# A change to a kernel

A Trainium2 kernel in raw Bass. Each change is traced through the code before it is run; then its result is given, and at the end why.

## The inputs

From the reference program:

~~~python
D_MODEL = 1024
BATCH = 1
SEQ = 256
DEPTH = 2
GRID_W = 64
CTX_LEN = 256
HEAD_DIM = 64
ROPE_BASE = 10000.0
EPS = 1e-6
NEG_INF = -1e30
ATTN_SCALE = HEAD_DIM ** -0.5
Q_BLOCK = 128
CHUNK = 128
A_GROUPS = 4
A_GROUP_DIM = 128
A_WIDTH = A_GROUPS * A_GROUP_DIM
B_HEADS = 4
B_QK_WIDTH = 2 * B_HEADS * HEAD_DIM
B_V_DIM = 2 * HEAD_DIM
B_V_WIDTH = B_HEADS * B_V_DIM
KV_START = 2 * A_WIDTH + B_QK_WIDTH
EVEN_IN = 2 * A_WIDTH + 2 * B_QK_WIDTH + B_V_WIDTH
EVEN_OUT = A_WIDTH + B_V_WIDTH
C_HEADS = 16
C_KV_HEADS = 4
C_GROUP = C_HEADS // C_KV_HEADS
WINDOW = 128
C_Q_WIDTH = C_HEADS * HEAD_DIM
C_KV_WIDTH = C_KV_HEADS * HEAD_DIM
C_IN = C_Q_WIDTH + 2 * C_KV_WIDTH
FFN_HIDDEN = ((8 * D_MODEL + 3 * 256 - 1) // (3 * 256)) * 256
N_EVEN = (DEPTH + 1) // 2
N_ODD = DEPTH // 2
CHUNK_2 = 64
SWA_HEADS = 8
SWA_KV_HEADS = 2
SWA_GROUP = SWA_HEADS // SWA_KV_HEADS
SWA_WINDOW = 128
SWA_WIN_CHUNKS = (SWA_WINDOW + CHUNK_2 - 1) // CHUNK_2
RWKV_HEADS = 4
RWKV_W_RANK = 64
def setup_inputs(seed=0):
    out = dict(first_inputs(seed))
    for name, value in second_inputs(seed + 1).items():
        if name != "x":
            out[name + "_2"] = value
    return out
def setup_inputs(seed=0):
    import zlib
    import numpy as np
    out = dict(_drawn_inputs(seed))
    spreads = {}
    factors = {'norm1_g': 4.962,
     'norm2_g': 4.889,
     'sgu_b': 2.839,
     'diff_lq1': 8.0,
     'diff_lk1': 2.965,
     'diff_lq2': 2.913,
     'diff_subln_g': 6.918,
     'odd_sink': 8.0,
     'swa_sinks_2': 8.0,
     'rwkv_w_up_2': 4.546,
     'rwkv_a0_2': 8.0,
     'rwkv_k_k_2': 6.424,
     'rwkv_k_a_2': 4.824,
     'rwkv_gn_g_2': 5.117,
     'rwkv_gn_b_2': 8.0,
     'gate_bias_2': 4.828,
     'router_b_2': 5.618}
    for name, (base, spread) in spreads.items():
        noise = np.random.default_rng([zlib.crc32(name.encode()), seed]).standard_normal(out[name].shape)
        drawn = base * np.exp(spread * noise) if base else spread * noise
        out[name] = __import__('jax').numpy.asarray(drawn.astype(out[name].dtype))
    for name, factor in factors.items():
        out[name] = (out[name] * factor).astype(out[name].dtype)
    return out
~~~

## The kernel

This version passes the check below. Parts that the changes do not touch are left out, as marked.

~~~python
from contextlib import ExitStack
from itertools import product
import numpy as np
import concourse.bass as bass
from concourse import mybir
F32 = mybir.dt.float32
F32R = mybir.dt.float32r
U32 = mybir.dt.uint32
ALU = mybir.AluOpType
ACT = mybir.ActivationFunctionType
AX_X = mybir.AxisListType.X
P = 128
D = 1024
KD = D // P
T = 256
TC = 256
TT = T + TC
# ... lines 18 to 24 left out
TILES = [(k, rank, 1 if kind is HALF else n, kind) for k, (rank, kinds) in enumerate(ROUNDS) for n, kind in enumerate(kinds)]
# ... lines 26 to 37 left out
AHEAD = 4
# ... lines 39 to 64 left out
    at, out = 0, {}
# ... lines 66 to 69 left out
PO, NPAR = offsets(PARAM_COLS)
CO, NCON = offsets(CONST_COLS)
# ... lines 72 to 77 left out
def constants():
# ... lines 79 to 88 left out
    half = j % 32 < 16
# ... lines 90 to 112 left out
    low = (r // 2 == c64 // 2) & (r > c64)
    high = (r // 2 == c64 // 2) & (r < c64)
    put("inv0", -low.astype(np.float32))
    put("inv0t", -high.astype(np.float32))
# ... lines 117 to 121 left out
    return c
GROUP = 4
ADA_GROUPS = 24
ADA_FIRST = 4
# ... lines 126 to 132 stand in the diff
MERGED = 8
LEVEL_GATES = 4
LEVELS_OPEN = 2 * KD - 3
SCAN_OPEN, SCAN_FIRST, SCAN_NEXT, SCAN_MID = (4, 4), 0, 1, 2
TAIL_GATES = (5, 6, 21)
STEPS = 16
def mixer_fill():
# ... lines 140 to 144 left out
    gate(sum(SWA_OPEN) + STEPS // 2 * PAIR_FILL + sum(SWA_TAIL))
# ... lines 146 to 150 left out
    gate(FOX_OPEN + STEPS // 2 * PAIR_FILL + sum(FOX_TAIL))
# ... lines 152 to 162 left out
    gate(sum(SCAN_OPEN) + SCAN_FIRST + 3 * SCAN_NEXT + 4 * SCAN_MID + sum(TAIL_GATES))
    branch(KD)
    assert sum(n for kind, n in order if kind == "gate") == len(PAIRS) * KD
    assert sum(n for kind, n in order if kind == "branch") == len(PAIRS)
# ... lines 167 to 183 left out
    def tiles(name, idx, cols, k=KD, row=0, width=P):
# ... lines 185 to 189 left out
        for kk in range(KD):
# ... lines 191 to 196 left out
        for kk in range(KD):
# ... lines 198 to 200 left out
        for kk in range(KD):
# ... lines 202 to 224 left out
    for half in range(2):
# ... lines 226 to 234 left out
    for half in range(2):
# ... lines 236 to 242 left out
        for kk in range(KD):
# ... lines 244 to 246 left out
        for kk in range(KD):
# ... lines 248 to 278 left out
def build(nc, stream, experts, params, consts, xin, final_rows, out):
    with ExitStack() as ctx:
        def sb(name, *shape, dt=F32):
            return ctx.enter_context(nc.sbuf_tensor(name, [P, *shape], dt))
        def sem(name):
            return ctx.enter_context(nc.semaphore(name))
# ... lines 285 to 288 left out
        with ExitStack() as weighing:
            weighing.enter_context(nc.sbuf_tensor("under_slots", [P, (RING + 2 * SPLIT) * CHUNK * P], F32))
            YEH = weighing.enter_context(nc.sbuf_tensor("YEH", [P, 2, D], F32R))
            YEL = weighing.enter_context(nc.sbuf_tensor("YEL", [P, 2, D], F32R))
        with ExitStack() as late:
            late.enter_context(nc.sbuf_tensor("under_late", [P, (RING + 2 * SPLIT) * CHUNK * P + KD * TT + NPAR + CO["rot"][0]], F32))
# ... lines 295 to 297 left out
        with ExitStack() as rounding:
            rounding.enter_context(nc.sbuf_tensor("under_rounded", [P, (RING + 2 * SPLIT) * CHUNK * P], F32))
            XR = rounding.enter_context(nc.sbuf_tensor("XR", [P, KD, TT], F32R))
        with ExitStack() as spare:
            spare.enter_context(nc.sbuf_tensor("under_x_low_more", [P, (RING + 2 * SPLIT) * CHUNK * P + KD * TT + X_MORE_AT], F32))
            X_LOW_MORE = spare.enter_context(nc.sbuf_tensor("X_LOW_MORE", [P, KD - X_LOW_TILES, T], F32R))
        with ExitStack() as second:
            second.enter_context(nc.sbuf_tensor("under_x_low", [P, (RING + 2 * SPLIT) * CHUNK * P + KD * TT + NPAR + X_LOW_AT], F32))
# ... lines 306 to 315 left out
        with ExitStack() as feed_forward:
            def ffb(name, *shape, dt=F32):
                return feed_forward.enter_context(nc.sbuf_tensor(name, [P, *shape], dt))
# ... lines 319 to 322 left out
        with ExitStack() as projecting:
            PH = projecting.enter_context(nc.sbuf_tensor("PH", [P, KD, TT], F32R))
            projecting.enter_context(nc.sbuf_tensor("gap0", [P, 4096], F32))
            CL = projecting.enter_context(nc.sbuf_tensor("CL", [P, KD, TT], F32R))
            CH1 = projecting.enter_context(nc.sbuf_tensor("CH1", [P, KD, T], F32R))
            PL = projecting.enter_context(nc.sbuf_tensor("PL", [P, KD, TT], F32R))
        with ExitStack() as routing:
            def rtb(name, *shape, dt=F32):
                return routing.enter_context(nc.sbuf_tensor(name, [P, *shape], dt))
            WHE, WLE = rtb("WHE", PAIR_SPLIT, 2 * CHUNK * P, dt=F32R), rtb("WLE", PAIR_SPLIT, 2 * CHUNK * P, dt=F32R)
            XTH, XTL = rtb("XTH", 2, D, dt=F32R), rtb("XTL", 2, D, dt=F32R)
            rtb("apart_xe", 48)
            XEH, XEL = rtb("XEH", KD, 2, P, dt=F32R), rtb("XEL", KD, 2, P, dt=F32R)
            rtb("apart_he", 16)
            HEH, HEL = rtb("HEH", 2, FH, P, dt=F32R), rtb("HEL", 2, FH, P, dt=F32R)
# ... lines 338 to 349 left out
        with ExitStack() as ending:
            ending.enter_context(nc.sbuf_tensor("under_tokens", [P, 2 * KD * TT], F32))
# ... lines 352 to 355 left out
        PHN, PLN, CLN = narrow(PH), narrow(PL), narrow(CL)
        EARLY_HI, EARLY_LO = (buffer[:, :, NARROW:NARROW + T + 2] for buffer in (AH, AL))
        SHIFT_COL, GAIN_COL = T, T + 1
        A = sb("A", KD, TT)
        S = sb("S", SCR)
        bank = [ctx.enter_context(nc.psum_tensor(f"bank{i}", [P, 512], F32)) for i in range(8)]
        NORM, ADA = bank[6], bank[7]
        FIRST_NORM = bank[5]
# ... lines 364 to 371 stand in the diff
            return par[:, lo + a:(hi if b is None else lo + b)]
        def cn(name, a=0, b=None):
            lo, hi = CO[name]
            return con[:, lo + a:(hi if b is None else lo + b)]
# ... lines 376 to 384 left out
        def small(at, n):
            return smalls[:, at:at + n]
# ... lines 387 to 407 left out
        ident, sel8 = cn("ident"), cn("sel8").rearrange("p (e c) -> p e c", e=8)
        SQM = view(18432 - 4096, KD, TT)
# ... lines 410 to 412 left out
        ET = view(AT + 3072, 2, 512)
        mx, nm, sm, es, rc, r2 = (small(4 * n, 4) for n in range(6))
        nsink = small(24, 32)
# ... lines 416 to 421 stand in the diff
        VT = view(14336, 4, TT)
        ST6 = view(AT, 16, 6)
        MV2 = view(AT + 96, 16, 2)
# ... lines 425 to 520 left out
        ada_row, ada_copied = sem("ada_row"), sem("ada_copied")
# ... lines 522 to 530 left out
        at_s, at_m, at_e, at_n = sem("att_scores"), sem("att_max"), sem("att_exp"), sem("att_normed")
        at_t, at_tv, at_o, at_out = sem("att_turned"), sem("att_turned_copy"), sem("att_pv"), sem("att_out")
        lam_sum, lam_exp = sem("lam_sum"), sem("lam_exp")
        gelu_v, v_var, v_root, v_normed = sem("gelu_v"), sem("v_var"), sem("v_root"), sem("v_normed")
        ready = sem("ready")
        gate_mm, gate_kept, gate_used = sem("gate_mm"), sem("gate_kept"), sem("gate_used")
# ... lines 537 to 543 stand in the diff
        router_kept = sem("router_kept")
        router_clear = sem("router_clear")
        route_mm, route_tables, slot_kept = sem("route_mm"), sem("route_tables"), sem("slot_kept")
        mask_ready, ranked, ranks_ready = sem("mask_ready"), sem("ranked"), sem("ranks_ready")
# ... lines 548 to 562 left out
        def unit(q, k, nk, mask, sink, vals, dst, last=True, bias=None, half=None):
            return dict(q=q, k=k, nk=nk, mask=mask, sink=sink, vals=vals, dst=dst, last=last, bias=bias, half=half)
        def units_even():
            us = []
            for h in range(4):
                for half in range(2):
                    k0 = half * T
                    for qt in range(2):
                        q0 = half * T + qt * P
                        for s in range(2):
                            b = s * HD
                            us.append(unit(Q0[b:b + HD, h, q0:q0 + P], K0[b:b + HD, h, k0:TT], TT - k0, None, None,
                                           [VV[:, t, h * P:(h + 1) * P] for t in range(2 * half, 4)],
                                           CAT0[:, 4 + h, q0:q0 + P], last=s == 1))
# ... lines 577 to 626 left out
        def _(sp):
# ... lines 628 to 632 left out
            def gate_fetched(g):
                if g in (0, PREP_ENDS[0], PREP_ENDS[1]):
                    sp.wait_ge(h_hi, PREP_PLACES[(0, PREP_ENDS[0], PREP_ENDS[1]).index(g)][4])
# ... lines 636 to 711 left out
        def _(pe):
# ... lines 713 to 742 left out
            def split_tile(o, hi, lo, k, fresh=False, hidden=False):
                for kk in range(k):
                    if fresh:
# ... lines 746 to 749 left out
                    c = slice(n % CHUNK * P, (n % CHUNK + 1) * P)
# ... lines 751 to 756 left out
                        ins.then_inc(split_begun, 1)
                    read_signal(pe.matmul(o, wh, lo(kk), start=False, stop=False))
                    ins = pe.matmul(o, wl, hi(kk), start=False, stop=kk == k - 1)
# ... lines 760 to 768 stand in the diff
                    pe.wait_ge(w_taken, s - st["gated"] + 1)
                    for t, (o, tt) in enumerate(zip(units, tts)):
                        wh, wl = (W[:, s % SPLIT, t * P:(t + 1) * P] for W in (WH, WL))
                        ins = pe.matmul(o, wh, hi(kk, tt), start=kk == 0, stop=False)
                        if t == 0:
                            ins.then_inc(split_begun, 1)
                        read_signal(pe.matmul(o, wh, lo(kk, tt), start=False, stop=False))
                        ins = pe.matmul(o, wl, hi(kk, tt), start=False, stop=kk == KD - 1)
                        if kk == KD - 1:
                            ins.then_inc(gemm_done, 1)
                    st["n"] += CHUNK
                    st["s"] += 1
            def early_group(ni):
                width = T if early_shift(ni) is None else T + 2
                units = [unit_begin()[:, 0:width] for _ in range(GROUP)]
                for kk in range(KD):
# ... lines 785 to 787 left out
                    for t, o in enumerate(units):
                        wh, wl = (W[:, s % SPLIT, t * P:(t + 1) * P] for W in (WH, WL))
                        hi, lo = EARLY_HI[:, kk, 0:width], early_lo_of(ni)[:, kk, 0:width]
# ... lines 791 to 793 left out
                        read_signal(pe.matmul(o, wh, lo, start=False, stop=False))
# ... lines 795 to 800 left out
                for tile_ in range(GROUP, EARLY_TILES):
                    early_tile(ni, unit_begin()[:, 0:width], width, tile_ == EARLY_TILES - 1)
            def early_tile(ni, o, width, last):
                for kk in range(KD):
# ... lines 805 to 810 left out
                    hi, lo = EARLY_HI[:, kk, 0:width], early_lo_of(ni)[:, kk, 0:width]
# ... lines 812 to 814 left out
                    read_signal(pe.matmul(o, wh, lo, start=False, stop=False))
                    ins = pe.matmul(o, wl, hi, start=False, stop=kk == KD - 1)
                    if last and kk < KD - 1:
# ... lines 818 to 840 left out
            def projection_group(*tts, apart=False):
                hi, lo = (PHN, PLN) if apart else (PH, PL)
                split_group(tts, lambda kk, tt: hi[:, kk, 0:tt], lambda kk, tt: lo[:, kk, 0:tt])
                st["alo"] += KD
            def projection(tt, m=P, fresh=False, apart=False):
                hi, lo = (PHN, PLN) if apart else (PH, PL)
# ... lines 847 to 854 stand in the diff
                norm_end(ni, tt)
            def split_tok_tiles(tiles, n, apart=False):
                hi, lo = (PHN, PLN) if apart else (PH, PL)
                units = [unit_begin()[:, 0:n * P] for _ in range(tiles)]
                for kk in range(KD):
# ... lines 860 to 864 left out
                    for t, o in enumerate(units):
                        tok = slice(t * P, (t + 1) * P)
# ... lines 867 to 869 left out
                        pe.matmul(o, lo[:, kk, tok], wh, start=False, stop=False)
# ... lines 871 to 879 left out
            def ada_quad(rows, g, h):
                lo, hi = next(b for b in ADA_BATCHES if b[0] <= g < b[1])
                gi, last = g - lo, g == hi - 1
                for q in range(4):
# ... lines 884 to 887 left out
                    ins = pe.matmul(rows[32 * q:32 * q + 8, :], cs[:, at:at + 8], w, start=gi == 0 and h == 0,
                                    stop=last and h == 1)
                    if kk < KD - 1 or not last:
# ... lines 891 to 894 left out
            def ada_turn(row):
                b = st["ada"]
                lo, hi = ADA_BATCHES[b]
                pe.wait_ge(ada_copied, b + 1)
# ... lines 899 to 955 left out
            def attention(us, kind, early, late=None):
# ... lines 957 to 976 left out
                for p in range(pairs + 2):
# ... lines 978 to 980 left out
                    if 1 <= p <= pairs:
                        if kind != "odd":
                            pe.wait_ge(at_n, a0 + 2 * p)
                            if p >= 2:
                                pe.wait_ge(at_tv, t0 + p - 1)
                        for s in (2 * p - 2, 2 * p - 1):
# ... lines 987 to 989 left out
                            if kind == "odd":
                                pe.wait_ge(at_n, a0 + s + 1)
# ... lines 992 to 1044 left out
            def branches(n):
                for p in range(st["p"], st["p"] + n):
                    i, j = PAIRS[p]
                    chunk, at, last = branch_place(st["layer"], p)
# ... lines 1049 to 1144 left out
            def back_to_tokens(k, halves=(0, 1)):
                for half in halves:
                    for i, _, kind in sides(k):
                        pe.wait_ge(e_yl, down_count(k, half, i))
                        for t in range(2):
                            o, last = bank[4 + 2 * half + t], i == len(TILES) - 1
# ... lines 1151 to 1201 left out
            def token_unit(k, p, q, kks):
                s, w = split_pair(p) % PAIR_SPLIT, 2 * unit_width(q)
                for kk in kks:
                    if k == 0 and q == 0:
                        pe.wait_ge(t_xl, kk + 1)
                    hi, lo = token_rows(XEH, kk), token_rows(XEL, kk)
# ... lines 1208 to 1247 left out
            def expert_round(k):
                hosted = HOSTED.get(k)
                for r in range(TILE_PAIRS):
                    p = TILE_PAIRS * k + r
                    q = min(r // 4, UNITS - 1)
                    if r == 0:
# ... lines 1254 to 1259 left out
                        if HALF in ROUNDS[k][1]:
                            pe.wait_ge(e_xb, sum(HALF in kinds for _, kinds in ROUNDS[:k + 1]))
# ... lines 1262 to 1313 left out
            def ffn_part(tt, ni=None, early=None):
# ... lines 1315 to 1319 left out
                for f in range(FH):
                    if f >= 2 if early is None else f >= EARLY_TILES // 2:
                        for half in range(2):
                            split_tile(unit_begin()[:, 0:tt], lambda kk: ah[:, kk, 0:tt], lambda kk: al[:, kk, 0:tt], KD,
                                       fresh=early is not None and f == EARLY_TILES // 2 and half == 0)
# ... lines 1325 to 1348 left out
            for j in range(GROUP, 12):
                projection(TT)
                pe.wait_ge(gemm_free, tile_unit(j - GROUP) + 1)
# ... lines 1352 to 1355 left out
            for t in range(4):
                b = unit_begin()
                for g in range(4):
                    mm(b[:, g * P:(g + 1) * P], VG[:, t, g * P:(g + 1) * P], pr("sgu_w", g * P, (g + 1) * P),
# ... lines 1360 to 1372 stand in the diff
            def ada_early(p):
                ada_slot(2 * p)
            def ada_late(p):
                ada_slot(2 * p + 1)
            def ada_odd(t):
# ... lines 1378 to 1380 left out
                if i == 8:
                    pe.wait_ge(ada_copied, len(ADA_BATCHES) - 1)
                ada_quad(ROWS_ODD, ADA_EVEN + i // 2, i % 2)
            def ada_odd_early(p):
# ... lines 1385 to 1401 stand in the diff
            for j in range(GROUP, 10 + GROUP):
                if j < 10:
                    projection(T)
                pe.wait_ge(gemm_free, u_q + tile_unit(j - GROUP) + 1)
                dup_unit(cn("rot"), kq_tile(j - GROUP)[:, 0:T], T)
# ... lines 1407 to 1412 left out
            pe.wait_ge(ada_copied, len(ADA_BATCHES))
# ... lines 1414 to 1416 left out
            out_projection(CH1, CLN, T, 3)
            ffn(2, T, 4, early=3)
            for l in range(2):
                early_group(4 + 2 * l)
                for j in range(EARLY_TILES, 22):
                    projection(T, fresh=j == EARLY_TILES, apart=True)
# ... lines 1423 to 1579 left out
        def _(act):
            st = dict(u=0, a=0, t=0, g=0, tmp=0, c=0, h=0, ada=0, p=0, pair=0, early=0)
            def f(o, i, fn, **kw):
                return nc.scalar.activation(o, i, fn, **kw)
            def copy_rows(rows, row):
                act.wait_ge(ada_row, st["ada"] + 1)
                f(row[:, :], rows[:, :], ACT.Copy).then_inc(ada_copied, 1)
# ... lines 1587 to 1601 left out
            def early_norm(ni, high, bias, eps, begin, limits):
# ... lines 1603 to 1624 left out
                for j in range(KD):
# ... lines 1626 to 1630 left out
                    if bias is None:
                        f(high[:, j, 0:T], X[:, j, 0:T], ACT.Copy).then_inc(n_a, 1)
                    else:
                        f(high[:, j, 0:T], SQ[:, j, 0:T], ACT.Identity, bias=bias(j, 0)).then_inc(n_a, 1)
# ... lines 1635 to 1637 left out
            def norm_root(ni, tt, eps):
                act.wait_ge(n_mm, ni + 1)
                if early_root(ni):
                    f(token_root[:, 0:tt // P], NORM[:, 0:tt // P], ACT.Sqrt, bias=eps).then_inc(n_root, 1)
                    return
                f(RS[:, 0:tt], (NORM if ni else FIRST_NORM)[:, 0:tt], ACT.Sqrt, bias=eps).then_inc(n_root, 1)
# ... lines 1644 to 1656 left out
            def x_written(ni, bias):
                for j in range(KD):
                    act.wait_ge(n_x, KD * ni + j + 1)
                    f(X[:, j, 0:T], SQ[:, j, 0:T], ACT.Identity, bias=bias(j, 0)).then_inc(n_out, 1)
                    if ni == 7:
                        f(token_rows(XEH, j), SQ[:, j, 0:T], ACT.Identity, bias=bias(j, 0)).then_inc(t_xh, 1)
            def attention(us, kind, gates_at=None):
# ... lines 1664 to 1677 left out
                for s in range(len(us)):
                    u, a, p = us[s], a0 + s, s // 2
                    act.wait_ge(at_m, a + 1)
                    if s >= 4:
                        if us[s - 4]["last"]:
                            act.wait_ge(at_t, t0 + (s - 3 if kind == "odd" else p - 1))
                        else:
                            act.wait_ge(at_n, a - 2)
                    src = bank[s % 4][:, 0:u["nk"]] if u["mask"] is None else SM[:, a % 2, 0:u["nk"]]
                    c = slice(a % 4, a % 4 + 1)
                    ins = f(E[:, a % 4, 0:u["nk"]], src, ACT.Exp, bias=nm[:, c], scale=SCALE, accum_out=sm[:, c])
                    if u["sink"] is not None:
                        ins = f(es[:, c], SINK(u["sink"]), ACT.Exp, bias=nm[:, c])
# ... lines 1691 to 1700 left out
                    if kind == "even":
                        if s == 3:
                            f(PH[:, 0:4, :], CAT0[:, 0:4, :], ACT.Copy).then_inc(a_hi, 1)
                        if s % 12 == 11:
# ... lines 1705 to 1714 stand in the diff
                if kind == "odd":
                    copy_rows(ROWS_ODD, ROWM1)
                if kind == "even":
# ... lines 1718 to 1723 left out
            def diff_part(n):
                return n // 2, slice(n % 2 * T, (n % 2 + 1) * T)
            def diff_square(n):
# ... lines 1727 to 1736 stand in the diff
                f(PH[:, 4 + h, cols], CAT0[:, 4 + h, cols], ACT.Copy).then_inc(a_hi, 1)
            def gates(l, n):
                for p in range(st["p"], st["p"] + n):
# ... lines 1740 to 1744 left out
                    f(gate_slot(p), bank[6 + g % 2][:, 0:T], ACT.Tanh, scale=0.5,
                      bias=pr(f"gate_b_{l}", i * KD + j, i * KD + j + 1)).then_inc(gate_kept, 1)
# ... lines 1747 to 1761 left out
            def project_limits(k):
                return [PROJ_START[k] + max(KD, 2 * (j + 1)) + AHEAD for j in range(KD)]
            def down_limits(c0):
                return [c0 + down_chunks(j) + AHEAD for j in range(KD)]
            def ffn_part(c0, tt, last, between, early):
                u0 = st["u"]
                for q in range(FH):
                    u = u0 + 2 * q
                    high_to(c0 + gate_chunks(q) + AHEAD)
                    if early and q < EARLY_TILES // 2:
                        high_to(c0 + gate_chunks(EARLY_TILES // 2) + AHEAD + q + 1)
                    if early and q < EARLY_TILES // 2:
                        act.wait_ge(early_gate, st["early"] + q + 1)
                        f(TMP[:, q % 2, 0:T], TMP[:, q % 2, 0:T], ACT.Silu, bias=shifts_of[:, 4 * q:4 * q + 1]).then_inc(act_tmp, 1)
# ... lines 1776 to 1878 left out
            def experts():
# ... lines 1880 to 1884 left out
                f(small(160, 1), pr("eps6"), ACT.Sqrt)
                for t in range(2):
                    act.wait_ge(z_var, t + 1)
                    f(ROOT[:, t:t + 1], MOMENTS[:, t, 1:2], ACT.Sqrt, bias=pr("eps5_scaled")).then_inc(z_root, 1)
# ... lines 1889 to 1893 left out
            f(small(160, 1), pr("eps6"), ACT.Sqrt)
# ... lines 1895 to 1897 left out
            norm_root(0, TT, pr("eps6"))
            copy_rows(ROWS_EVEN, ROWM)
            st["c"] = PROJ_START[0]
            high_to(PROJ_START[0] + AHEAD)
            norm_written(0, TT, PH, norm_sh(0, 0))
# ... lines 1903 to 1912 left out
            f(VRS, VRS, ACT.Sqrt, bias=pr("eps6")).then_inc(v_root, 1)
            act.wait_ge(lam_sum, 1)
            f(lam[:, 2:4], lam[:, 0:2], ACT.Exp).then_inc(lam_exp, 1)
            st["u"] = 20
# ... lines 1917 to 1926 stand in the diff
            tail = ffn(0, 2, TT)
            parts_stored(0)
            norm(2, TT, PH, norm_sh(1, 0), pr("eps6"), **tail)
# ... lines 1930 to 1934 left out
            high_to(PROJ_START[3] + AHEAD)
# ... lines 1936 to 1938 left out
            early_norm(3, AHN, norm_sh(1, 1), pr("eps6"), begin=st["u"], limits=project_limits(3))
# ... lines 1940 to 1942 left out
            early_norm(4, PHN, None, pr("eps6"), **tail)
            for l in range(2):
# ... lines 1945 to 1953 left out
                f(FC[0:4, 3, :], FC[0:4, 3, :], ACT.Ln, bias=1.0).then_inc(fox_ln, 1)
# ... lines 1955 to 1964 left out
                f(KNORM, KNORM, ACT.Sqrt).then_inc(rw_given, 1)
# ... lines 1966 to 1974 left out
                f(YS, YS, ACT.Sqrt, bias=pr("epsgn")).then_inc(rw_given, 1)
# ... lines 1976 to 1986 left out
                def between(q):
                    if q == 1:
                        x_written(5, lambda j, s: pr("ln1b_0", j, j + 1))
# ... lines 1990 to 1998 left out
        def _(dve):
            V = nc.vector
            st = dict(u=0, a=0, g=0, tmp=0, chain=0, c=0, h=0, p=0, pair=0)
            def link(ins):
                st["chain"] += 1
                ins.then_inc(dve_chain, 1)
                dve.wait_ge(dve_chain, st["chain"])
# ... lines 2006 to 2016 left out
            def mark(semaphore, before=None):
# ... lines 2018 to 2021 left out
                V.memset(small(140 + slot, 1), 0.0).then_inc(semaphore, 1)
# ... lines 2023 to 2157 left out
            def projections(k, outs, limit, ni=None, tt=T, taken=0):
                end, done = PROJ_START[k] + taken, 0
                st["c"] = max(st["c"], end)
                for d, chunks, put in outs:
                    end += chunks
                    low_to(min(PROJ_START[k] + limit, end + AHEAD))
# ... lines 2164 to 2175 left out
            def input_low(high, low, src, n0):
                for j in range(KD):
                    dve.wait_ge(a_hi, n0 + j + 1)
                    V.tensor_tensor(low[:, j, 0:T], src[:, j, 0:T], high[:, j, 0:T].bitcast(F32),
                                    ALU.subtract).then_inc(a_lo, 1)
            def grouped(j):
                return KD if j == 0 else 0 if j < GROUP else 2
            def tok(dsts, chunks):
                return [(d, chunks if i == 0 else 0, None) for i, d in enumerate(dsts)]
            def rope(q, j):
                b = take()[:, 0:T]
                dve.wait_ge(gemm_free, st["u"] - 1)
# ... lines 2188 to 2198 stand in the diff
                dve.wait_ge(a_hi, 1 + n + 1)
                ins = V.tensor_tensor(CL[:, 4 + h, cols], CAT0[:, 4 + h, cols], PH[:, 4 + h, cols].bitcast(F32), ALU.subtract)
                if n % 2:
                    ins.then_inc(a_lo, 1)
            def attention(us, kind):
                diff, pairs = kind == "even", len(us) // 2
                a0, g0 = st["a"], st["g"]
                def normalise(s):
                    u, a = us[s], a0 + s
                    c = slice(a % 4, a % 4 + 1)
                    e = E[:, a % 4, 0:u["nk"]]
                    dve.wait_ge(at_e, a + 1)
# ... lines 2211 to 2223 stand in the diff
                for s in range(len(us)):
                    if diff:
                        if s == 6:
# ... lines 2227 to 2236 stand in the diff
                    dve.wait_ge(at_s, a + 1)
                    if s >= 2:
                        dve.wait_ge(at_e, a - 1)
# ... lines 2240 to 2243 left out
                        link(V.reduce_max(mx[:, c], b, AX_X))
                    if u["sink"] is not None:
                        V.tensor_scalar(nm[:, c], mx[:, c], -SCALE, nsink[:, u["sink"]:u["sink"] + 1],
# ... lines 2247 to 2258 stand in the diff
            def branches(l, n):
                for p in range(st["p"], st["p"] + n):
                    i, j = PAIRS[p]
                    b, kept = take()[:, 0:T], gate_slot(p)
                    dve.wait_ge(gate_kept, l * len(PAIRS) + p + 1)
                    if i == 0:
                        free(V.scalar_tensor_tensor(ACC[:, j, :], kept, 1.0, b, ALU.add, ALU.mult))
                        V.memset(small(161 + KD * l + j, 1), 0.0).then_inc(gate_used, 1)
# ... lines 2267 to 2275 left out
            def low_to(upto):
                while st["c"] < min(upto, CHUNKS):
                    c, s = st["c"], split_index(st["c"])
                    dve.wait_ge(w_hi, s - gates_before(c) + 1)
                    V.tensor_tensor(WL[:, s % SPLIT, :], ring[:, c % RING, :], WH[:, s % SPLIT, :].bitcast(F32),
                                    ALU.subtract).then_inc(w_taken, 1)
                    for g in preps_of(c):
                        dve.wait_ge(prep_hi, g + 1)
                        V.tensor_tensor(prep_low(g).bitcast(F32R), prep_low(g), prep_high(g), ALU.subtract).then_inc(prep_lo, 1)
                    st["c"] += 1
# ... lines 2286 to 2335 left out
            def tokens_low(n):
# ... lines 2337 to 2339 left out
                low, high = (by_halves(x[:, n // 2, at]) for x in (XTL, XTH))
                V.tensor_tensor(low, token_sum(n // 2, n % 2), high.bitcast(F32), ALU.subtract).then_inc(xt_lo, 1)
# ... lines 2342 to 2380 left out
            def token_low(k, q):
                dve.wait_ge(t_hh, UNITS * k + q + 1)
                for n in range(unit_width(q) // P):
                    high = HEH[:, :, 2 * q + n, :].bitcast(F32)
# ... lines 2385 to 2613 left out
            def modulation(l, lo, hi):
# ... lines 2615 to 2617 left out
                bias = pr(f"ada_b{l}", lo, hi).unsqueeze(2).broadcast_to([P, hi - lo, 2])
# ... lines 2619 to 2655 left out
            link(V.memset(small(159, 1), 0.0))
            low_to(PROJ_START[0] + 38)
# ... lines 2658 to 2661 left out
            low_to(PROJ_START[0] + 40)
            ll = pr("lqk").rearrange("p (a b) -> p a b", a=4)
            V.tensor_tensor_reduce(SQM[:, 7, 0:64], ll[:, 0, :], ll[:, 1, :], 1.0, 0.0, ALU.mult, ALU.add, lam[:, 0:1])
            V.tensor_tensor_reduce(SQM[:, 7, 64:128], ll[:, 2, :], ll[:, 3, :], 1.0, 0.0, ALU.mult, ALU.add,
                                   lam[:, 1:2]).then_inc(lam_sum, 1)
            dve.wait_ge(v_root, 1)
            link(V.reciprocal(VRS, VRS))
# ... lines 2669 to 2675 left out
            link(V.tensor_tensor(lam[:, 5:6], lam[:, 3:4], lam[:, 2:3], ALU.subtract))
            link(V.tensor_scalar(lam[:, 4:5], lam[:, 5:6], -LAM_INIT, None, ALU.add))
            link(V.tensor_scalar(lam[:, 6:7], pr("subln"), 1.0 - LAM_INIT, None, ALU.mult))
            copy_units([VV[:, t, :] for t in range(4)])
            sgub = pr("sgu_b").rearrange("p (g c) -> p g c", g=4)
            for t in range(4):
                b = take()[:, :].rearrange("p (g c) -> p g c", g=4)
                link(V.tensor_tensor(CAT0[:, 0:4, t * P:(t + 1) * P], b, sgub, ALU.add))
                free(V.tensor_tensor(CAT0[:, 0:4, t * P:(t + 1) * P], CAT0[:, 0:4, t * P:(t + 1) * P],
                                     U0[:, :, t * P:(t + 1) * P], ALU.mult))
            settled()
            go()
# ... lines 2688 to 2698 stand in the diff
            link(gains(0, 1, "n2g"))
            projections(1, [(X[:, j, :], grouped(j), lambda d, b, j=j: residual_parts(j, b, TT, lambda j, s: mod[:, 0, 16 + j, s:s + 1]))
                            for j in range(KD)], 16 + AHEAD, 1, TT)
# ... lines 2702 to 2707 left out
            norm(2, TT, lambda j, s: modg[:, 2, j, s:s + 1], lambda j, s: mod[:, 1, j, s:s + 1], PH, PL)
            link(V.tensor_scalar(nsink[:, 0:16], pr("odd_sink"), -1.0, None, ALU.mult))
            low_to(PROJ_START[2] + KD + AHEAD)
            copy_units([kq_tile(j) for j in range(GROUP)])
            for j in range(GROUP, 10 + GROUP):
                if j < 10:
                    low_to(PROJ_START[2] + 2 * (j + 1) + AHEAD)
                    copy_units([kq_tile(j)])
                rope(kq_tile(j - GROUP)[:, 0:T], j - GROUP)
# ... lines 2717 to 2725 left out
            low_to(PROJ_START[3] + AHEAD)
# ... lines 2727 to 2730 left out
            projections(3, [(X[:, j, 0:T], grouped(j), lambda d, b, j=j: residual_parts(j, b, T, lambda j, s: mod[:, 1, 16 + j, s:s + 1]))
                            for j in range(KD)], 16 + AHEAD, 3, T)
            settled()
            early_norm(3, lambda j, s: modg[:, 3, j, s:s + 1], lambda j, s: mod[:, 1, 24 + j, s:s + 1], AHN, ALN,
                       FFN_START[2] + AHEAD, early_hidden_tiles(range(2)))
# ... lines 2736 to 2988 left out
EARLY_TILES = 6
# ... lines 2990 to 3005 left out
FFN_START, PROJ_START = stream_plan()[1:]
# ... lines 3007 to 3018 left out
assert sum(count for _, _, count, _, _ in PREP_PLACES) == len(GATES_OF_ALL)
# ... lines 3020 to 3036 left out
    return sum(n not in GATES_OF_ALL for n in range(c % RING, c + 1, RING))
# ... lines 3038 to 3066 left out
    return sum(tiles_of(n) for n in range(k))
# ... lines 3068 to 3107 left out
    at = TILE_PAIRS * rounds.index(k)
# ... lines 3109 to 3123 left out
def kernel(**inputs):
# ... lines 3125 to 3145 left out
    def put(name, v):
        lo, hi = PO[name]
# ... lines 3148 to 3168 left out
    for l in range(2):
# ... lines 3170 to 3177 left out
        lo, hi = PO[f"fbias_{l}"]
# ... lines 3179 to 3193 left out
~~~

## The check

Each version is built for the chip and then run in the instruction-level simulator with its race detector on. The run must end, and the outputs must be finite and agree with the reference within bounds. A version can fail by a data race, a semaphore race, a deadlock, NaN or inf, wrong values, a read of memory that it has not written, or a refusal by the build. The simulator fills memory that was never written with NaN and refuses most reads of bytes that still belong to an earlier tile.

## Change 1, to the kernel above

~~~diff
--- before.py
+++ after.py
@@ -126,7 +126,7 @@
 ADA_BATCHES = ((0, 4), (4, 8), (8, 12), (12, 16), (16, 20), (20, 24))
 ADA_EVEN = 16
 ADA_SLOTS = (0, 1, 2, 4, 5, 6, 8, 9, 13, 14, 15, 16, 18, 19, 20, 21, 25, 26, 27, 28, 30, 31, 32, 33)
-DIFF_SLOTS = (9, 13, 17, 21, 25, 29)
+HEAD_MEANS, HEAD_SPREAD = (13, 21, 29), (16, 18, 24, 26, 32, 34)
 PAIRS = [(i, j) for i in (0, 2, 3, 1) for j in range(KD)]
 PAIR_FILL, SWA_TAIL, FOX_TAIL = 4, (5, 4), (6, 6)
 SWA_OPEN, FOX_OPEN = (3, 4), 4
@@ -364,8 +364,10 @@
         ROWS_EVEN, ROWS_ODD = bank[6], bank[7]
         def ada_col(g):
             return (96 + T if g >= 12 else 0) + 2 * CHUNK * (g % 12)
-        def DIFF(n):
-            return bank[7][:, 96:96 + T] if n < 6 else bank[n - 6][:, 0:T]
+        def HEAD_MEAN(h):
+            return bank[7][:, 448:452] if h < 3 else bank[1][:, 0:4]
+        def HEAD_ROOT(n):
+            return bank[7][:, 96:96 + T] if n < 6 else bank[0][:, (n - 6) * T:(n - 5) * T]
         MEAN = bank[7]
         def pr(name, a=0, b=None):
             lo, hi = PO[name]
@@ -416,6 +418,7 @@
         lam = small(60, 8)
         cs = small(177, 8 * KD + 6)
         token_root = small(252, 4)
+        sum_square, head_root = small(270, 16), small(286, 4)
         shifts_of = small(256, 2 * EARLY_TILES)
         Q0, K0, U0, VG, VV = (view(2048 * n, 4, TT) for n in range(5))
         CAT0 = view(10240, KD, TT)
@@ -537,7 +540,7 @@
         prep_hi, prep_lo = sem("gate_weight_hi"), sem("gate_weight_lo")
         x_highs = sem("x_highs")
         diff_sq, diff_mean, diff_root = sem("diff_sq"), sem("diff_mean"), sem("diff_root")
-        diff_normed = sem("diff_normed")
+        diff_diag, diff_spread, diff_normed = sem("diff_diag"), sem("diff_spread"), sem("diff_normed")
         fox_pre, fox_e, fox_ln = sem("fox_pre"), sem("fox_exp"), sem("fox_log")
         rw_low, rw_asked, rw_given = sem("rw_low"), sem("rw_asked"), sem("rw_given")
         top_v, top_e = sem("top_v"), sem("top_e")
@@ -760,9 +763,11 @@
                     st["n"] += 1
                     st["s"] += n % CHUNK == CHUNK - 1
                 ins.then_inc(gemm_done, 1)
-            def split_group(tts, hi, lo, fresh=True):
+            def split_group(tts, hi, lo, fresh=True, between=None):
                 units = [unit_begin()[:, 0:tt] for tt in tts]
                 for kk in range(KD):
+                    if between is not None:
+                        between(kk)
                     if fresh:
                         pe.wait_ge(a_lo, st["alo"] + kk + 1)
                     n, s = st["n"], st["s"]
@@ -847,8 +852,8 @@
                 split_tile(unit_begin()[0:m, 0:tt], lambda kk: hi[:, kk, 0:tt], lambda kk: lo[:, kk, 0:tt], KD, fresh)
                 if fresh:
                     st["alo"] += KD
-            def out_projection(high, low, tt, ni):
-                split_group((tt,) * GROUP, lambda kk, n: high[:, kk, 0:n], lambda kk, n: low[:, kk, 0:n])
+            def out_projection(high, low, tt, ni, between=None):
+                split_group((tt,) * GROUP, lambda kk, n: high[:, kk, 0:n], lambda kk, n: low[:, kk, 0:n], between=between)
                 st["alo"] += KD
                 for j in range(GROUP, KD):
                     split_tile(unit_begin()[:, 0:tt], lambda kk: high[:, kk, 0:tt], lambda kk: low[:, kk, 0:tt], KD)
@@ -1360,13 +1365,16 @@
                        True, True, g == 3)
             ready_wait()
             def ada_slot(t):
-                b, r = divmod(t, 12)
-                if r == 1 and b or t == 35:
-                    if t > DIFF_SLOTS[0]:
-                        pe.wait_ge(diff_root, sum(d < t for d in DIFF_SLOTS))
+                if t == 25:
+                    pe.wait_ge(ada_copied, st["ada"] + 1)
+                if t in (13, 28, 35):
+                    if t > 13:
+                        pe.wait_ge(diff_normed, sum(d < t for d in HEAD_SPREAD))
                     ada_turn(ROWM)
-                if t in DIFF_SLOTS:
-                    diff_square_mean(DIFF_SLOTS.index(t))
+                if t in HEAD_MEANS:
+                    head_means(HEAD_MEANS.index(t))
+                if t in HEAD_SPREAD:
+                    head_spread(HEAD_SPREAD.index(t))
                 if t in ADA_SLOTS:
                     n = ADA_SLOTS.index(t)
                     ada_quad(ROWS_EVEN, ADA_FIRST + n // 2, n % 2)
@@ -1385,17 +1393,33 @@
                 ada_odd(2 * p)
             def ada_odd_late(p):
                 ada_odd(2 * p + 1)
-            def diff_square_mean(n):
-                pe.wait_ge(diff_sq, n + 1)
-                if 0 < n < 6:
-                    pe.wait_ge(diff_root, n)
-                pe.matmul(DIFF(n), cn("mean_e"), SQM[:, n // 2, n % 2 * T:(n % 2 + 1) * T],
-                          start=True, stop=True).then_inc(diff_mean, 1)
+            def head_means(h):
+                pe.wait_ge(diff_sq, 2 * h + 2)
+                if 0 < h < 3:
+                    pe.wait_ge(diff_normed, 2 * h)
+                for t in range(4):
+                    ins = pe.matmul(HEAD_MEAN(h)[:, t:t + 1], SQM[:, h, t * P:(t + 1) * P], cn("mean_e", 0, 1),
+                                    start=True, stop=True)
+                ins.then_inc(diff_mean, 1)
+            def head_spread(n):
+                h, half = divmod(n, 2)
+                pe.wait_ge(diff_diag, h + 1)
+                if half and n < 6:
+                    pe.wait_ge(diff_normed, n)
+                for t in range(2):
+                    at = half * T + t * P
+                    ins = pe.matmul(HEAD_ROOT(n)[:, t * P:(t + 1) * P], cn("mean_e"), SQM[:, 4 + h, at:at + P],
+                                    start=True, stop=True)
+                ins.then_inc(diff_spread, 1)
+            def last_head(kk):
+                if kk == 1:
+                    head_means(3)
+                if kk == 4:
+                    head_spread(6)
+                    head_spread(7)
             attention(units_even(), "even", ada_early, ada_late)
             whole_end()
-            for n in (6, 7):
-                diff_square_mean(n)
-            out_projection(PH, CL, TT, 1)
+            out_projection(PH, CL, TT, 1, last_head)
             ffn(2, TT, 2)
             u_q = st["u"]
             projection_group(TT, TT, T, T)
@@ -1705,10 +1729,10 @@
                             copy_rows(ROWS_EVEN, ROWM)
                         if s % 4 == 0 and s >= 8:
                             diff_square((s - 8) // 4)
-                        if s in DIFF_SLOTS:
-                            diff_sqrt(DIFF_SLOTS.index(s))
-                        if s % 4 == 0 and s >= 12:
-                            diff_high((s - 12) // 4)
+                        if s in HEAD_MEANS:
+                            head_roots(HEAD_MEANS.index(s))
+                        if s >= 18 and s % 8 in (2, 4):
+                            diff_high((s - 18) // 8 * 2 + (s % 8 == 4))
                 if kind == "odd":
                     turned_copy(len(us) - 2)
                 turned_copy(len(us) - 1)
@@ -1727,10 +1751,12 @@
                 h, cols = diff_part(n)
                 act.wait_ge(at_out, 2 * (n + 1))
                 f(SQM[:, h, cols], CAT0[:, 4 + h, cols], ACT.Square).then_inc(diff_sq, 1)
-            def diff_sqrt(n):
-                h, cols = diff_part(n)
-                act.wait_ge(diff_mean, n + 1)
-                f(SQM[:, 4 + h, cols], DIFF(n), ACT.Sqrt, bias=pr("eps6")).then_inc(diff_root, 1)
+            def head_roots(h):
+                act.wait_ge(diff_mean, h + 1)
+                for t in range(4):
+                    ins = f(head_root[:, t:t + 1], HEAD_MEAN(h)[:, t:t + 1], ACT.Sqrt,
+                            bias=sum_square[:, 4 * h + t:4 * h + t + 1])
+                ins.then_inc(diff_root, 1)
             def diff_high(n):
                 h, cols = diff_part(n)
                 act.wait_ge(diff_normed, n + 1)
@@ -1917,10 +1943,12 @@
             attention(units_even(), "even")
             st["c"] = PROJ_START[1]
             high_to(PROJ_START[1] + AHEAD)
-            for n in (6, 7):
-                diff_square(n)
-                diff_sqrt(n)
-                diff_high(n - 1)
+            diff_square(6)
+            diff_high(4)
+            diff_square(7)
+            diff_high(5)
+            head_roots(3)
+            diff_high(6)
             diff_high(7)
             norm(1, TT, AH, norm_sh(0, 1), pr("eps6"), begin=20 + 8 + 4, limits=project_limits(1))
             st["u"] = 40
@@ -2188,11 +2216,17 @@
                 link(V.tensor_tensor(RT1[:, 0, :], b, cn("sin"), ALU.mult))
                 link(V.tensor_tensor(RT1[:, 1, :], q, cn("cos"), ALU.mult))
                 free(V.tensor_tensor(q, RT1[:, 0, :], RT1[:, 1, :], ALU.add))
+            def head_diagonals(h):
+                dve.wait_ge(diff_root, h + 1)
+                link(V.reciprocal(head_root, head_root))
+                for t in range(4):
+                    ins = V.tensor_scalar(SQM[:, 4 + h, t * P:(t + 1) * P], ident, head_root[:, t:t + 1], float(P),
+                                          ALU.mult, ALU.mult)
+                ins.then_inc(diff_diag, 1)
             def diff_norm(n):
                 h, cols = n // 2, slice(n % 2 * T, (n % 2 + 1) * T)
-                dve.wait_ge(diff_root, n + 1)
-                link(V.reciprocal(SQM[:, 4 + h, cols], SQM[:, 4 + h, cols]))
-                V.scalar_tensor_tensor(CAT0[:, 4 + h, cols], CAT0[:, 4 + h, cols], lam[:, 6:7], SQM[:, 4 + h, cols],
+                dve.wait_ge(diff_spread, n + 1 if n < 6 else 8)
+                V.scalar_tensor_tensor(CAT0[:, 4 + h, cols], CAT0[:, 4 + h, cols], lam[:, 6:7], HEAD_ROOT(n),
                                        ALU.mult, ALU.mult).then_inc(diff_normed, 1)
             def diff_low(n):
                 h, cols = n // 2, slice(n % 2 * T, (n % 2 + 1) * T)
@@ -2211,13 +2245,14 @@
                     if u["sink"] is not None:
                         link(V.tensor_tensor(sm[:, c], sm[:, c], es[:, c], ALU.add))
                     link(V.reciprocal(rc[:, c], sm[:, c]))
-                    if not diff or not u["last"]:
+                    if not diff:
                         V.tensor_scalar(e, e, rc[:, c], None, ALU.mult).then_inc(at_n, 1)
                     else:
-                        link(V.tensor_tensor(r2[:, c], rc[:, c], lam[:, 4:5], ALU.mult))
-                        dve.wait_ge(at_n, a)
+                        d = slice((a - 1) % 4, (a - 1) % 4 + 1)
+                        link(V.scalar_tensor_tensor(r2[:, c], rc[:, c], lam[:, 4:5], sm[:, d], ALU.mult, ALU.mult))
+                        V.scalar_tensor_tensor(sum_square[:, s // 2:s // 2 + 1], sm[:, d], 1e-6, sm[:, d], ALU.mult, ALU.mult)
                         V.scalar_tensor_tensor(e, e, r2[:, c], E[:, (a - 1) % 4, 0:u["nk"]],
-                                               ALU.mult, ALU.add).then_inc(at_n, 1)
+                                               ALU.mult, ALU.add).then_inc(at_n, 2)
                 def copy_out(p):
                     dve.wait_ge(at_o, g0 + p + 1)
                     V.tensor_copy(us[2 * p + 1]["dst"], pv_bank(kind)[:, 0:P]).then_inc(at_out, 1)
@@ -2227,10 +2262,12 @@
                             dve.wait_ge(a_hi, 1)
                             V.tensor_tensor(CL[:, 0:4, :], CAT0[:, 0:4, :], PH[:, 0:4, :].bitcast(F32),
                                             ALU.subtract).then_inc(a_lo, 4)
-                        if s % 4 == 3 and s >= 11:
-                            diff_norm((s - 11) // 4)
-                        if s % 4 == 1 and s >= 13:
-                            diff_low((s - 13) // 4)
+                        if s >= 15 and s % 8 == 7:
+                            head_diagonals((s - 15) // 8)
+                        if s >= 17 and s % 8 in (1, 3):
+                            diff_norm((s - 17) // 8 * 2 + (s % 8 == 3))
+                        if s >= 21 and s % 8 in (5, 7):
+                            diff_low((s - 21) // 8 * 2 + (s % 8 == 7))
                     u, a = us[s], a0 + s
                     c = slice(a % 4, a % 4 + 1)
                     b = bank[s % 4][:, 0:u["nk"]]
@@ -2247,12 +2284,16 @@
                                         ALU.mult, ALU.min).then_inc(at_m, 1)
                     else:
                         V.tensor_scalar(nm[:, c], mx[:, c], -SCALE, None, ALU.mult).then_inc(at_m, 1)
-                    if s:
+                    if s and (not diff or s % 2 == 0):
                         normalise(s - 1)
                     if s >= 5 and s % 2:
                         copy_out((s - 5) // 2)
                 normalise(len(us) - 1)
+                if diff:
+                    diff_norm(4)
                 copy_out(pairs - 2)
+                if diff:
+                    diff_norm(5)
                 copy_out(pairs - 1)
                 st["a"] += len(us)
                 st["g"] += pairs
@@ -2688,11 +2729,13 @@
             attention(units_even(), "even")
             st["c"] = PROJ_START[1]
             low_to(PROJ_START[1] + 2)
+            diff_low(4)
             diff_low(5)
+            head_diagonals(3)
+            low_to(PROJ_START[1] + AHEAD)
             diff_norm(6)
-            low_to(PROJ_START[1] + AHEAD)
+            diff_norm(7)
             diff_low(6)
-            diff_norm(7)
             diff_low(7)
             dve.wait_ge(ada_done, 2)
             modulation(0, 16, 48)
~~~

### Trace

1. The hunks, in order.
- `DIFF_SLOTS` becomes `HEAD_MEANS` (13, 21, 29) and `HEAD_SPREAD` (16, 18, 24, 26, 32, 34).
- `HEAD_MEAN(h)` is `bank[7][:, 448:452]`, or `bank[1][:, 0:4]` for h = 3. `HEAD_ROOT(n)` is `bank[7][:, 96:352]`, or halves of `bank[0]` for n = 6, 7.
- New smalls: `sum_square` at 270..285, `head_root` at 286..289.
- New semaphores `diff_diag`, `diff_spread`.
- `split_group` and `out_projection` take a `between` hook.
- `ada_slot`: turns at t = 13, 28, 35, an `ada_copied` wait at 25, `diff_normed` waits.
- PE: `head_means`, `head_spread`, `last_head` replace `diff_square_mean`.
- ACT: `head_roots` replaces `diff_sqrt`; `diff_high` moves; new tail.
- DVE: `head_diagonals` is new, `diff_norm` reads `HEAD_ROOT`, `normalise` runs for odd units only and increments `at_n` by 2; new tail.

2. Smalls. `shifts_of` is 256..267, so 270..289 is free of the printed names. The width of `smalls` is left out, so the bound cannot be checked.

3. Algebra. The new row is e0 + r2·e1 with r2 = rc1·λ·sm0, which is sm0 times the old row. The mean square grows by sm0², and the bias is `1e-6·sm0²`, so the root grows by sm0 and the factor cancels. Index: pair p = 4h + 2·half + qt, and token tile t = 2·half + qt, so `sum_square[:, 4h+t]` matches `s // 2`. The spread matmul of `mean_e` with diag(128/root) gives 1/root per token column if `mean_e` holds 1/128 everywhere; that constant is left out. The values agree.

4. `at_n` counts. There are 32 units. DVE calls `normalise(s-1)` at s = 2, 4, …, 30, then `normalise(31)`: 16 calls, 2 each, so `at_n` takes 2, 4, …, 32 (a0 = 0). PE waits `a0 + 2 * p`, always even. ACT's unchanged code reads:
`if us[s - 4]["last"]: wait at_t … else: act.wait_ge(at_n, a - 2)`.
The else branch applies to even s, since `last = s == 1`. For s = 4 the target is 2, for s = 30 it is 28. All targets are even and reached exactly. At s = 4, `at_n >= 2` means `normalise(1)` finished reading `E[:, 0]` and, as earlier DVE work in that call, `sm[:, 0]`. That closes the overwrite of slot 0. The total of 32 is kept for the odd layer.

5. The removed wait `dve.wait_ge(at_n, a)` guarded the read of `E[:, (a-1)%4]` after DVE scaled it. DVE no longer writes it; ACT's exp does, and `at_e >= a + 1` counts both exps. Closed.

6. `sum_square`: the DVE write carries no increment and no `link`. The reader is ACT `head_roots(0)` at s = 13, after `diff_mean >= 1`, after `diff_sq >= 2`, after `at_out >= 4`, which is `copy_out(3)` at DVE s = 11. Column 3 is written in `normalise(7)` at DVE s = 8, with linked instructions between. The chain holds through later DVE completions; DVE's queue is in order according to the Trainium skill ("PSUM — Partial Sum Buffer").

7. Timing of the PE slots. The body of PE `attention` around `early` and `late` is left out; slot t runs at p = t // 2. Deadlock test for h = 0: PE t = 13 waits `diff_sq >= 2` (ACT s = 12, needing `at_out >= 4`). ACT s = 13 waits `diff_mean 1`; DVE s = 15 waits `diff_root 1`; PE t = 16 waits `diff_diag 1`; DVE s = 17 waits `diff_spread 1`; PE t = 18 waits `diff_normed 1`; ACT s = 18 `diff_high(0)` waits `diff_normed 1`; DVE s = 21 `diff_low(0)` waits `a_hi 2`. DVE s = 15 precedes the max of unit 15 and follows `normalise(13)`, so PE at p = 7, 8 is not blocked before t = 16 unless it needs `at_n >= 16` first: p = 8 waits `at_n >= 16`, given by `normalise(15)` at DVE s = 16, before s = 17. No cycle appears.

8. Bank 7 now has PE writes (means, spreads, `ada_turn` into `ADA`), ACT reads (`head_roots`) and DVE reads (`diff_norm`, new). The same page warns that any two engines on one bank collide, disjoint columns included. Sequence for the first head:
- t = 13: `ada_turn`, then `head_means(0)`; ACT reads after `diff_mean`.
- t = 16: write after `diff_diag 1`, which follows `diff_root 1`. Ordered.
- t = 18: waits `diff_normed 1`. Ordered.
- t = 21: waits `diff_normed 2`. t = 24 waits `diff_diag 2`. t = 26 waits `diff_normed 3`.
- t = 28: `sum(d < 28)` = 4, so the turn waits `diff_normed 4`; DVE gives it at s = 27.
- t = 29: waits 4. t = 32 waits `diff_diag 3`. t = 34 waits `diff_normed 5`, given after `normalise(31)`.
- t = 35: waits 6, `diff_norm(5)` after `copy_out(14)`. That copy waits `at_o 15`; whether PE issues that product before t = 34 and 35 sits in omitted lines. With p = 17 and the turn at p = 15 for pair 14, it lies earlier.
Every bank 7 access is chained. Does `start=True` harm the ADA columns? Only bits clear, and the old code started matmuls there too; whether `ada_turn` accumulates is omitted.

9. Bank 6. The second turn moved from 25 to 28, and with it the `ada_copied` wait. At t = 25 `st["ada"]` is the batch still unturned, so the new wait uses the same value the old turn used before the next `start=True` quad. Closed by that line.

10. Tail banks. `HEAD_MEAN(3)` is bank 1 and `HEAD_ROOT(6, 7)` bank 0, written inside `split_group`, whose four units come from `unit_begin`. Before the change these banks were used and ACT-read while the projection began, which suggests the units lie elsewhere at first; the old order shows reads concurrent with the group, but `unit_begin` is omitted. The later `split_tile` units may reach banks 0 and 1; kk = 7 waits `a_lo` for `diff_low(7)`, which follows `diff_norm(7)` and `diff_root 4`. That orders them. `diff_norm(6)` waits `diff_spread 8`, so both bank 0 writes finish first. Bank 1's last attention reader, the exp of unit 29, precedes `diff_sq 8`.

11. Tail liveness. PE kk = 1 waits `diff_sq 8`; ACT gets there after `high_to`, `diff_square(6)`, `diff_high(4)`, the last two needing only DVE attention-tail events. kk = 0 needs `w_taken` from `low_to(+2)`. DVE then runs `diff_low(4, 5)` and `head_diagonals(3)`, waiting on PE kk = 1, which runs `between` before its weight wait. kk = 1..3 need chunks through `low_to(+4)`, issued before `diff_norm(6)` blocks on kk = 4. Chunks 0..3 cover them if one chunk serves each kk. `a_lo` order stays: 4, then n = 1, 3, 5, 7. `a_hi` order stays 0..7.

12. `head_root` reuse: ACT rewrites it for head h after `diff_mean` h + 1, after `diff_normed 2h`, after the diagonals of head h - 1; for h = 3, ACT's `diff_high(5)` covers it. `SQM[:, 7]` was the `lam` scratch, written earlier on DVE before links. Operands are legal: one PSUM input in `diff_norm`; four one-column fp32 matmuls.

13. Weighing. No printed line shows a fault. The riskiest new access is DVE's read of bank 7 against `ada_turn`, closed by the `diff_normed` waits of 4 and 6. Remaining risk lies in omitted lines: the `smalls` width, an unseen bank 7 reader, the unsignalled `sum_square` write. The forecast is a pass.

Verdict before the run: it passes the check (chance of passing: 66 in 100).

### Result

The version passed the check. It also gave the right result on a Trainium2 chip.

## Why change 1 passed

A near version failed with a data race:

~~~text
PsumBankConflict: PSUM bank conflict (core 0): DVE READ(bank0) and the earlier PE WRITE(bank0) both use PSUM bank 0, partitions 0-31, and nothing orders them: the earlier instruction is PE instruction #857 and engine DVE is only synchronized with PE instructions through #855.
Prior Instruction I-6177 :  PE Matmult out=[dt.float32@bank0_set+384:[[512, 128], [1, 128]]] in=[dt.float32@S_set+18304:[[23040, 128], [1, 128]], dt.float32@con_set+264:[[6032, 128], [1, 128]]] start_tensor_calc=True stop_tensor_calc=True tile_size=(128, 128) tile_position=(0, 0)  update:S[diff_spread]++1
[cut]
~~~

From that version to this one:

~~~diff
--- before.py
+++ after.py
@@ -2226,5 +2226,5 @@
             def diff_norm(n):
                 h, cols = n // 2, slice(n % 2 * T, (n % 2 + 1) * T)
-                dve.wait_ge(diff_spread, n + 1)
+                dve.wait_ge(diff_spread, n + 1 if n < 6 else 8)
                 V.scalar_tensor_tensor(CAT0[:, 4 + h, cols], CAT0[:, 4 + h, cols], lam[:, 6:7], HEAD_ROOT(n),
                                        ALU.mult, ALU.mult).then_inc(diff_normed, 1)
~~~

The exposed place is the tail, where both halves of the last head's spread share one PSUM bank. `HEAD_ROOT(6)` is `bank[0][:, 0:256]` and `HEAD_ROOT(7)` is `bank[0][:, 256:512]`. `last_head` issues `head_spread(6)` and `head_spread(7)` back to back, and the PE guard `if half and n < 6` skips n = 7. The order therefore rests on `dve.wait_ge(diff_spread, n + 1 if n < 6 else 8)`.

In the near version `diff_norm(6)` waited for 7. The message names a PE write at `bank0_set+384` updating `diff_spread`: column 256 + 128, the last matmul of `head_spread(7)`, #857. DVE was synchronized only through #855, two matmuls earlier, which fits the end of `head_spread(6)`. The read is in `diff_norm(6)`, the only call whose wait the diff changes. It touches columns 0 to 255, disjoint from that write.

The rule comes from the Trainium skill, "PSUM — Partial Sum Buffer": two engines on one bank and quadrant collide even on disjoint columns, with an error status and wrong reads. The message applies the same rule. Waiting for 8 puts all four writes before both reads. For n below 6, PE's next bank 7 write waits on `diff_normed`, so `n + 1` suffices there. No chip run of the near version is shown.

The trace in hindsight. Step 10 decided it: "`diff_norm(6)` waits `diff_spread 8`, so both bank 0 writes finish first". Steps 2 (width of `smalls`), 3 (contents of `mean_e`), 7 and 8 (body of PE `attention`, `ada_turn`), 9, 10 (`unit_begin`) and 11 (one chunk per kk) rested on left-out lines or guesses; step 10's placing of the units leaned on the old code. The pass settles the bound, the algebra, liveness, the bank 7 chain and the unsignalled `sum_square` write for the checker. Step 13 ranked bank 7 as riskiest, while the near version broke on bank 0.

To carry over. When a change packs two matmul outputs into column halves of one PSUM bank and PE writes them back to back, check that the reader of the first half waits for the count of the last write into that bank, not only for its own half.
